# Start-up rework: the first modulation jobs and the first norm's square sum change engines, and the initial loads are reordered

A Trainium2 kernel in raw Bass, reviewed for correctness before it was run.

## The reference

~~~python
import jax, jax.numpy as jnp
from jax import lax
import numpy as np
D_MODEL = 1024
BATCH = 1
SEQ = 512
DEPTH = 2
N_MIXERS = 2
HEAD_DIM = 64
N_HEADS = D_MODEL // HEAD_DIM
DILATED_GROUPS = ((128, 1), (512, 4), (2048, 16))
N_GROUPS = len(DILATED_GROUPS)
ROPE_THETA = 500000.0
ROPE_DIM = HEAD_DIM // 4
BLK = 64
CONV_WIDTH = 3
FFN_HIDDEN = -(-8 * D_MODEL // (3 * 256)) * 256
NORM_EPS = 1e-6
NEG_INF = -1e30
kernel_name = "hybrid_dilated_attn_shortconv_adaln_encoder"
def rms_norm(x, g):
    xf = x.astype(jnp.float32)
    r = lax.rsqrt(jnp.mean(xf * xf, axis=-1, keepdims=True) + NORM_EPS)
    return (xf * r).astype(x.dtype) * g
def modulate(h, shift, scale):
    return h * (1 + scale) + shift
def rope_partial(x, pos):
    half = ROPE_DIM // 2
    inv = ROPE_THETA ** (-jnp.arange(half, dtype=jnp.float32) * (2.0 / ROPE_DIM))
    ang = pos.astype(jnp.float32)[:, None] * inv[None, :]
    cos = jnp.cos(ang)[None, :, None, :]
    sin = jnp.sin(ang)[None, :, None, :]
    xr = x[..., :ROPE_DIM].astype(jnp.float32)
    x1, x2 = xr[..., :half], xr[..., half:]
    rot = jnp.concatenate([x1 * cos - x2 * sin, x2 * cos + x1 * sin], axis=-1).astype(x.dtype)
    return jnp.concatenate([rot, x[..., ROPE_DIM:]], axis=-1)
def banded_window_attention(q, k, v, half_window):
    N, L, H, Dh = q.shape
    nb = -(-L // BLK)
    Lp = nb * BLK
    qb = jnp.pad(q, ((0, 0), (0, Lp - L), (0, 0), (0, 0))).reshape(N, nb, BLK, H, Dh)
    def neighbourhood(t):
        t = jnp.pad(t, ((0, 0), (BLK, Lp - L + BLK), (0, 0), (0, 0))).reshape(N, nb + 2, BLK, H, Dh)
        return jnp.concatenate([t[:, :-2], t[:, 1:-1], t[:, 2:]], axis=2)
    kb, vb = neighbourhood(k), neighbourhood(v)
    qpos = jnp.arange(nb)[:, None] * BLK + jnp.arange(BLK)[None, :]
    kpos = jnp.arange(nb)[:, None] * BLK - BLK + jnp.arange(3 * BLK)[None, :]
    kp = kpos[:, None, :]
    mask = (jnp.abs(qpos[:, :, None] - kp) <= half_window) & (kp >= 0) & (kp < L)
    s = jnp.einsum('nbqhd,nbkhd->nbhqk', qb, kb, preferred_element_type=jnp.float32) * (Dh ** -0.5)
    s = jnp.where(mask[None, :, None], s, NEG_INF)
    m = jnp.max(s, axis=-1, keepdims=True)
    p = jnp.exp(s - m)
    l = jnp.sum(p, axis=-1, keepdims=True)
    o = jnp.einsum('nbhqk,nbkhd->nbqhd', p.astype(v.dtype), vb, preferred_element_type=jnp.float32)
    o = o / jnp.transpose(l, (0, 1, 3, 2, 4))
    lse = jnp.transpose((m + jnp.log(l))[..., 0], (0, 1, 3, 2))
    o = o.reshape(N, Lp, H, Dh)[:, :L]
    lse = lse.reshape(N, Lp, H)[:, :L]
    return o, lse
def dilated_attention(q, k, v, dilation, half_window):
    B, S, H, Dh = q.shape
    L = S // dilation
    def split(t):
        return t.reshape(B, L, dilation, H, Dh).transpose(0, 2, 1, 3, 4).reshape(B * dilation, L, H, Dh)
    o, lse = banded_window_attention(split(q), split(k), split(v), half_window)
    o = o.reshape(B, dilation, L, H, Dh).transpose(0, 2, 1, 3, 4).reshape(B, S, H, Dh)
    lse = lse.reshape(B, dilation, L, H).transpose(0, 2, 1, 3).reshape(B, S, H)
    return o, lse
def dilated_mixture_mixer(h, w_qkv, w_o, pos):
    B, S, _ = h.shape
    qkv = (h @ w_qkv).reshape(B, S, N_GROUPS, 3, N_HEADS, HEAD_DIM)
    outs, lses = [], []
    for g, (window, dil) in enumerate(DILATED_GROUPS):
        q = rope_partial(qkv[:, :, g, 0], pos)
        k = rope_partial(qkv[:, :, g, 1], pos)
        o, lse = dilated_attention(q, k, qkv[:, :, g, 2], dil, window // (2 * dil))
        outs.append(o)
        lses.append(lse)
    wts = jax.nn.softmax(jnp.stack(lses, axis=0), axis=0)
    o = jnp.einsum('gbsh,gbshd->bshd', wts, jnp.stack(outs, axis=0))
    return o.reshape(B, S, D_MODEL).astype(h.dtype) @ w_o
def short_conv_mixer(h, w_in, conv_w, w_out):
    b_gate, c_gate, u = jnp.split(h @ w_in, 3, axis=-1)
    z = lax.conv_general_dilated(
        c_gate * u, conv_w[:, None, :], window_strides=(1,),
        padding=[((CONV_WIDTH - 1) // 2, (CONV_WIDTH - 1) // 2)],
        dimension_numbers=('NWC', 'WIO', 'NWC'), feature_group_count=D_MODEL)
    return (b_gate * z) @ w_out
def swiglu_ffn(h, w_in, w_out):
    g, u = jnp.split(h @ w_in, 2, axis=-1)
    return (jax.nn.silu(g) * u) @ w_out
def setup_inputs(seed: int = 0) -> dict:
    key = jax.random.key(seed)
    ks = jax.random.split(key, 16)
    D, F = D_MODEL, FFN_HIDDEN
    n_a = (DEPTH + N_MIXERS - 1) // N_MIXERS
    n_b = DEPTH // N_MIXERS
    nrm = lambda k, shape, fan: jax.random.normal(k, shape, jnp.float32) * (fan ** -0.5)
    return {
        "x": jax.random.normal(ks[0], (BATCH, SEQ, D), jnp.float32),
        "c": jax.random.normal(ks[1], (BATCH, D), jnp.float32),
        "attn_w_qkv": nrm(ks[2], (n_a, D, N_GROUPS * 3 * D), D),
        "attn_w_o": nrm(ks[3], (n_a, D, D), D),
        "conv_w_in": nrm(ks[4], (n_b, D, 3 * D), D),
        "conv_w": nrm(ks[5], (n_b, CONV_WIDTH, D), CONV_WIDTH),
        "conv_w_out": nrm(ks[6], (n_b, D, D), D),
        "ada_w": nrm(ks[7], (DEPTH, D, 6 * D), D),
        "ada_b": 0.02 * jax.random.normal(ks[8], (DEPTH, 6 * D), jnp.float32),
        "norm_mix_g": 1.0 + 0.02 * jax.random.normal(ks[9], (DEPTH, D), jnp.float32),
        "norm_ffn_g": 1.0 + 0.02 * jax.random.normal(ks[10], (DEPTH, D), jnp.float32),
        "ffn_w_in": nrm(ks[11], (DEPTH, D, 2 * F), D),
        "ffn_w_out": nrm(ks[12], (DEPTH, F, D), F),
        "final_g": 1.0 + 0.02 * jax.random.normal(ks[13], (D,), jnp.float32),
    }
def reference(x, c, attn_w_qkv, attn_w_o, conv_w_in, conv_w, conv_w_out, ada_w, ada_b,
              norm_mix_g, norm_ffn_g, ffn_w_in, ffn_w_out, final_g):
    pos = jnp.arange(x.shape[1], dtype=jnp.int32)
    cond = jax.nn.silu(c)
    for i in range(DEPTH):
        mod = (cond @ ada_w[i] + ada_b[i])[:, None, :]
        sh1, sc1, g1, sh2, sc2, g2 = jnp.split(mod, 6, axis=-1)
        h = modulate(rms_norm(x, norm_mix_g[i]), sh1, sc1)
        j = i // N_MIXERS
        if i % N_MIXERS == 0:
            y = dilated_mixture_mixer(h, attn_w_qkv[j], attn_w_o[j], pos)
        else:
            y = short_conv_mixer(h, conv_w_in[j], conv_w[j], conv_w_out[j])
        x = x + g1 * y
        h = modulate(rms_norm(x, norm_ffn_g[i]), sh2, sc2)
        x = x + g2 * swiglu_ffn(h, ffn_w_in[i], ffn_w_out[i])
    return rms_norm(x, final_g)
_drawn_inputs = setup_inputs
def setup_inputs(seed=0):
    import zlib
    import numpy as np
    out = dict(_drawn_inputs(seed))
    spreads = {}
    factors = {'norm_ffn_g': 2.885, 'norm_mix_g': 3.16, 'final_g': 2.779}
    for name, (base, spread) in spreads.items():
        noise = np.random.default_rng([zlib.crc32(name.encode()), seed]).standard_normal(out[name].shape)
        drawn = base * np.exp(spread * noise) if base else spread * noise
        out[name] = __import__('jax').numpy.asarray(drawn.astype(out[name].dtype))
    for name, factor in factors.items():
        out[name] = (out[name] * factor).astype(out[name].dtype)
    return out
~~~

## The kernel before

This version passed the check below.

Parts that the change does not touch are left out, as marked.

~~~python
from contextlib import ExitStack
import numpy as np
import concourse.bass as bass
from concourse import mybir
F32 = mybir.dt.float32
F32R = mybir.dt.float32r
ALU = mybir.AluOpType
ACT = mybir.ActivationFunctionType
AX_X = mybir.AxisListType.X
P = 128
D = 1024
S = 512
KT = D // P
F = 2816
FT = F // P
FH = FT // 2
DH = 64
GROUPS = 3
CLS = 4
EPS = 1e-6
SCALE = DH ** -0.5
NEG = -1e30
WIN = DH
WSTART = (0, 16, 48, 64)
HEAD_PAIRS = 4
BLOCKS = 8
SLAB = BLOCKS * P
RING = 3
HALF_SLABS = 36
WO0 = 2 * HALF_SLABS
FFN0 = WO0 + KT
FFN_SLABS = 2 * (2 * FH + FH)
CONV_IN = FFN0 + FFN_SLABS
CONV_OUT = CONV_IN + 3 * KT
FFN1 = CONV_OUT + KT
SLABS = FFN1 + FFN_SLABS
AJ = 512
ARING = 4
JOBS_START = 4
JOBS_L0 = 12
JOBS = 24
UNITS = 4 * 2 * CLS
STEPS = 6
TILE_UNIT = {(8 * i + 7) // STEPS - 1: i for i in range(6)}
ALONE = 8 * (HEAD_PAIRS - 1)
LAG = 2
FFO_SLAB = tuple((FH * m + FH - 1) // BLOCKS for m in range(KT))
V_BANK = ((0, 1, 2, 3), (4, 5, 0, 1), (2, 3, 4, 5))
CHUNKS_PAIR = ((0, 1), (2,), (3,), (4, 5), (6,), (7,))
CHUNKS_FFN = tuple(tuple(divmod(c, 8) for c in range(a, b)) for a, b in ((0, 6), (6, 11), (11, 16)))
LINKS_PAIR = 23
FFO_BANK = (0, 1, 2, 3, 4, 5, 4, 5)
# ... lines 53 to 55 left out
def encoder(nc, xT, cT, wstream, adaw, adab, gains, convw, masks, rope, ident, outT):
    with ExitStack() as ctx:
# ... lines 58 to 63 left out
        def sem(name):
            return ctx.enter_context(nc.semaphore(name))
# ... lines 66 to 71 left out
        aring = sb("ada_ring", [P, ARING, AJ])
        acc = sb("ada_acc", [P, 2, AJ])
        modv = sb("mod", [P, 12 * KT])
        bias = sb("ada_bias", [P, 12 * KT])
        cond = sb("cond", [P, KT])
        gain = sb("gains", [P, 5 * KT])
        aff = sb("mod_gain", [P, 4 * KT])
# ... lines 79 to 81 left out
        eps = sb("eps", [P, 1])
        std = sb("rms", [P, CLS])
        rstd = sb("rstd", [P, CLS])
        region = at[0]
        cosT = sb("cos", [P, S])
        sinT = sb("sin", [P, S])
        mask = sb("mask", [P, CLS, S + 2 * P])
        V = sb("v", [P, GROUPS, CLS, S])
# ... lines 90 to 110 left out
        zb = sb("conv_z", [P, S])
        sq = sb("squares", [P, KT, S])
        ssum = sb("square_sum", [P, S])
        xr = sb("x_rstd", [P, 2, S])
        assert at[0] <= nc.sbuf_usable_end, at[0]
        ps = ctx.enter_context(nc.psum_tensor("ps", [P, 8, 512], F32))
        flat = ps[:, :, :].rearrange("p b n -> p (b n)")
        MODB = 7
        SBANK, PTB, OB = 2, 4, 6
        NB = 6
        raw_in = [sem(f"raw_in{i}") for i in range(RING)]
        hi_ready = sem("hi_ready")
        lo_ready = sem("lo_ready")
        slab_done = sem("slab_done")
        ada_in = [sem(f"ada_in{i}") for i in range(ARING)]
        ada_acc = sem("ada_acc")
        ada_red = sem("ada_red")
        small_in = sem("small_in")
        tables_in = sem("tables_in")
        id_in = sem("id_in")
        x_in = sem("x_in")
        cond_ready = sem("cond_ready")
        setup = sem("setup")
        sq_ready = sem("sq_ready")
        ssum_ready = sem("ssum_ready")
        ssq_ready = sem("ssq_ready")
        std_ready = sem("std_ready")
        rstd_ready = sem("rstd_ready")
        xr_ready = sem("xr_ready")
        rb_ready = sem("rb_ready")
        part_sum = sem("part_sum")
        hhi_ready = sem("hhi_ready")
        h_ready = sem("h_ready")
        v_done = sem("v_done")
        v_act = sem("v_act")
        v_dve = sem("v_dve")
        rope_raw = sem("rope_raw")
        rope_read = sem("rope_read")
        q0_hi = sem("q0_hi")
        qk_ready = sem("qk_ready")
        s_done = sem("s_done")
        s_read = sem("s_read")
        exp_done = sem("exp_done")
# ... lines 154 to 170 left out
        def wblk(t, slot, b, n=P):
            return t[:, slot, b * P:b * P + n]
        def s_bank(u):
            return SBANK if u < ALONE or u % 2 else 0
        def classes(ap):
            return ap.rearrange("p (m r) -> p r m", r=CLS)
        U_WO, U_F0, U_CO = KT, 3 * KT, 4 * KT
        block = ctx.enter_context(nc.Block())
        @block.sync
        def _(sp):
            def load_slab(q, c):
                n = 3 * q + c
                if not (isinstance(n, int) and n < RING):
                    sp.wait_ge(lo_ready, n - 2)
                sp.dma_start(raw[:, c % RING, :], wstream[n]).then_inc(raw_in[c % RING], 16)
            def load_ada(job, k):
                if not (isinstance(job, int) and job == 0 and k < ARING):
                    sp.wait_ge(ada_acc, 8 * job + k - 3)
                sp.dma_start(aring[:, k % ARING, :], adaw[job, k]).then_inc(ada_in[k % ARING], 16)
            sp.dma_start(cond[:, :], cT).then_inc(small_in, 16)
            sp.dma_start(bias[:, :], adab).then_inc(small_in, 16)
            sp.dma_start(gain[:, :], gains).then_inc(small_in, 16)
            for job in range(JOBS_START):
                for k in range(8):
                    load_ada(job, k)
                    if job < 2 and k % 2:
                        t = 4 * job + k // 2
                        sp.dma_start(x[:, t, :], xT[:, t, :]).then_inc(x_in, 16)
                if job == 0:
                    sp.dma_start(idn[:, :], ident).then_inc(id_in, 16)
                if job == 1:
                    for n in range(RING):
                        load_slab(0, n)
            sp.dma_start(cw[:, :], convw).then_inc(tables_in, 16)
            sp.dma_start(cosT[:, :], rope[0]).then_inc(tables_in, 16)
            sp.dma_start(sinT[:, :], rope[1]).then_inc(tables_in, 16)
            sp.dma_start(mask[:, :, :], masks).then_inc(tables_in, 16)
            with sp.Fori(0, 2) as hf:
                with sp.Fori(0, 4) as i:
                    for c in range(3):
                        load_slab(hf * 12 + i + 1, c)
                with sp.Fori(0, 4) as pr:
                    for c in range(6):
                        for k in CHUNKS_PAIR[c]:
                            load_ada(JOBS_START + hf * 4 + pr, k)
                        load_slab(hf * 12 + pr * 2 + 5, c)
            sp.wait_ge(hid_lo, KT)
            sp.dma_start(x[:, :, :], xT).then_inc(x_in, 16)
            for m in range(KT):
                load_slab(WO0 // 3 + 1, m)
            for half in range(2):
                n0 = FFN0 + half * 3 * FH + RING
                with sp.Fori(0, 3) as i:
                    for t in range(3):
                        for jj, k in CHUNKS_FFN[t]:
                            load_ada(JOBS_L0 + half * 6 + i * 2 + jj, k)
                        for s in range(2):
                            load_slab(i * 2 + n0 // 3, n0 % 3 + 2 * t + s)
                n1 = n0 + 18
                with sp.Fori(0, 5) as i:
                    for c in range(3):
                        load_slab(i + n1 // 3, n1 % 3 + c)
            n0 = CONV_IN + RING
            trips, rest = divmod(SLABS - n0, 3)
            with sp.Fori(0, trips) as i:
                for c in range(3):
                    load_slab(i + n0 // 3, n0 % 3 + c)
            for c in range(rest):
                load_slab(trips + n0 // 3, n0 % 3 + c)
            for t in range(KT):
                sp.wait_ge(fin_ready, t + 1)
                sp.dma_start(outT[:, t, :], sq[:, t, :]).then_inc(out_done, 16)
            sp.wait_ge(out_done, 16 * KT)
        @block.gpsimd
        def _(pool):
            def low(q, c):
                n = 3 * q + c
                pool.wait_ge(hi_ready, n + 1)
                s = c % RING
                nc.gpsimd.tensor_tensor(wlo[:, s, :], raw[:, s, :], whi[:, s, :].bitcast(F32),
                                        ALU.subtract).then_inc(lo_ready, 1)
            for t in range(1, KT - 1):
                pool.wait_ge(sq_ready, t + 1)
                if t > 1:
                    pool.wait_ge(part_sum, t - 1)
                ins = nc.gpsimd.tensor_tensor(ssum[:, :], sq[:, 0, :] if t == 1 else ssum[:, :], sq[:, t, :], ALU.add)
                ins.then_inc(part_sum if t < KT - 2 else ssum_ready, 1)
            trips, rest = divmod(SLABS, 3)
            with pool.Fori(0, trips) as i:
                for c in range(3):
                    low(i, c)
            for c in range(rest):
                low(trips, c)
        @block.scalar
        def _(act):
            def high(q, c):
                n = 3 * q + c
                if isinstance(n, int):
                    if n >= SLABS:
                        return
                    if n >= RING:
                        act.wait_ge(slab_done, n - 2)
                else:
                    act.wait_ge(slab_done, n - 2)
                act.wait_ge(raw_in[c % RING], (q + c // RING) * 16 + 16)
                nc.scalar.copy(whi[:, c % RING, :], raw[:, c % RING, :]).then_inc(hi_ready, 1)
            def square(i, t, upd):
                if upd is None:
                    act.wait_ge(x_in, 16 * KT)
                else:
                    act.wait_ge(x_upd, upd + t + 1)
                nc.scalar.activation(sq[:, t, :], x[:, t, :], ACT.Square).then_inc(sq_ready, 1)
            def norm_out(i, vec):
                act.wait_ge(ssq_ready, i + 1)
                nc.scalar.activation(std[:, :], ps[:, NB, 0:CLS], ACT.Sqrt, bias=eps[:, 0:1],
                                     scale=1.0 / D).then_inc(std_ready, 1)
                if vec is None:
                    return
                for t in range(KT):
                    act.wait_ge(xr_ready, i * KT + t + 1)
                    nc.scalar.activation(hh[:, t, :], xr[:, t % 2, :], ACT.Identity,
                                         bias=modv[:, vec + t:vec + t + 1]).then_inc(hhi_ready, 1)
            act.wait_ge(small_in, 48)
            nc.scalar.activation(cond[:, :], cond[:, :], ACT.Silu).then_inc(cond_ready, 1)
            for t in range(KT):
                square(0, t, None)
            for n in range(RING):
                high(0, n)
            norm_out(0, SH1)
            with act.Fori(0, 2) as hf:
                for g in range(GROUPS):
                    for s in range(4):
                        high(hf * 12, 4 * g + s + RING)
                    for tt in (0, 1):
                        act.wait_ge(v_done, hf * 9 + 3 * g + tt + 1)
                        nc.scalar.copy(V[:, g, tt, :], ps[:, V_BANK[g][tt], :]).then_inc(v_act, 1)
                def tile_parts(pr, i):
                    e = pr % 2
                    if i < 2:
                        act.wait_ge(rope_raw, hf * 8 + 2 * pr + i + 1)
                    if i == 0:
# ... lines 312 to 323 left out
                def take_t(u):
                    if u % 4 == 0 and u:
                        act.wait_ge(pv_done, hf * 8 + u // 4)
                    act.wait_ge(pt_done, hf * UNITS + u + 1)
# ... lines 328 to 335 left out
                for i in range(6):
                    high(hf * 12, 12 + i + RING)
                    tile_parts(0, i)
                for u in range(UNITS + LAG):
                    pr, i = u // 8 + 1, TILE_UNIT.get(u % 8)
                    tile = i is not None and pr < HEAD_PAIRS
                    if u < UNITS:
                        probs(u)
                    if tile:
                        high(hf * 12, 12 + 6 * pr + i + RING)
                        tile_parts(pr, i)
                    if u >= LAG:
                        take_t(u - LAG)
                    if u % 8 == LAG and u > 8:
                        take_o(u // 8 - 1)
                take_o(HEAD_PAIRS - 1)
            for t in range(KT):
                act.wait_ge(o_ready, t + 1)
                nc.scalar.copy(hh[:, t, :], x[:, t, :]).then_inc(hid_hi, 1)
            for m in range(KT):
                high(WO0 // 3, m + RING)
                square(1, m, 0)
            def ffn(i, base, upd):
                norm_out(i, SH2 if i == 1 else L1 + SH2)
                for half in range(2):
                    n0 = base + half * 3 * FH
                    def gated(slabs, t):
                        act.wait_ge(slab_done, slabs)
                        nc.scalar.activation(gate[:, t % 3, :], ps[:, 2 * (t % 3), :],
                                             ACT.Silu).then_inc(gate_ready, 1)
                    with act.Fori(0, 3) as it:
                        for t in range(3):
                            gated(it * 6 + (n0 + 2 * t + 1), t)
                            for s in range(2):
                                high(it * 2 + n0 // 3, n0 % 3 + 2 * t + s + RING)
                    for t in range(9, FH):
                        gated(n0 + 2 * t + 1, t)
                        for s in range(2):
                            high(0, n0 + 2 * t + s + RING)
                    for s in range(FH):
                        high(0, n0 + 2 * FH + s + RING)
                        if half and s in FFO_SLAB:
                            square(i + 1, FFO_SLAB.index(s), upd + KT)
            ffn(1, FFN0, U_WO)
            norm_out(2, L1 + SH1)
            with act.Fori(0, KT // 2) as it:
                for t in range(2):
                    for s in range(3):
                        high(it * 2 + CONV_IN // 3, CONV_IN % 3 + 3 * t + s + RING)
                    act.wait_ge(slab_done, it * 6 + (CONV_IN + 3 * t + 2))
                    nc.scalar.copy(cbuf[:, t, :], ps[:, 3 * t + 1, :]).then_inc(cpy_ready, 1)
            for m in range(KT):
                high(0, CONV_OUT + m + RING)
                square(3, m, U_F0)
            ffn(3, FFN1, U_CO)
            norm_out(4, None)
        @block.vector
        def _(dve):
            step = {"base": 0, "n": 0}
            def link(ins):
                step["n"] += 1
                ins.then_inc(link_dve, 1)
                dve.wait_ge(link_dve, step["base"] + step["n"])
            def enter(reg, per):
                step["saved"] = step["base"] + step["n"]
                step["base"], step["n"], step["per"] = reg * per + step["saved"], 0, per
            def leave(trips):
                assert step["n"] == step["per"], step
                step["base"], step["n"] = step["saved"] + trips * step["per"], 0
            def ada_chunk(job, k, par):
                dve.wait_ge(ada_in[k % ARING], job * 32 + 16 * (k // ARING) + 16)
                src = aring[:, k % ARING, :]
                if k == 0:
                    if not (isinstance(job, int) and job < 2):
                        dve.wait_ge(ada_red, job - 1)
                    nc.vector.tensor_scalar(acc[:, par, :], src, cond[:, 0:1], None, ALU.mult).then_inc(ada_acc, 1)
                else:
                    dve.wait_ge(ada_acc, job * 8 + k)
                    nc.vector.scalar_tensor_tensor(out=acc[:, par, :], in0=src, scalar=cond[:, k:k + 1],
                                                   in1=acc[:, par, :],
                                                   op0=ALU.mult, op1=ALU.add).then_inc(ada_acc, 1)
            def mod_add(job, jobs):
                dve.wait_ge(ada_red, job + jobs)
                c = bass.ds(job * 4, 4 * jobs)
                link(nc.vector.tensor_tensor(modv[:, c], ps[:, MODB, c], bias[:, c], ALU.add))
            def add_square(i, t):
                if 0 < t < KT - 1:
                    dve.wait_ge(sq_ready, i * KT + t + 1)
                if t == 1:
                    link(nc.vector.tensor_tensor(ssum[:, :], sq[:, 0, :], sq[:, 1, :], ALU.add))
                elif 1 < t < KT - 2:
                    link(nc.vector.tensor_tensor(ssum[:, :], ssum[:, :], sq[:, t, :], ALU.add))
                elif t == KT - 2:
                    nc.vector.tensor_tensor(ssum[:, :], ssum[:, :], sq[:, t, :], ALU.add).then_inc(ssum_ready, 1)
            def norm(i, vec):
                if vec is not None:
                    a = slice(KT * i, KT * i + KT)
                    sc = slice(vec, vec + KT)
                    link(nc.vector.scalar_tensor_tensor(out=aff[:, a], in0=modv[:, sc], scalar=1.0,
                                                        in1=gain[:, KT * i:KT * i + KT],
                                                        op0=ALU.add, op1=ALU.mult))
                dve.wait_ge(std_ready, i + 1)
                nc.vector.reciprocal(rstd[:, :], std[:, :]).then_inc(rstd_ready, 1)
                dve.wait_ge(rb_ready, i + 1)
                for t in range(KT):
                    if vec is None:
                        nc.vector.scalar_tensor_tensor(out=sq[:, t, :], in0=x[:, t, :],
                                                       scalar=gain[:, KT * i + t:KT * i + t + 1],
                                                       in1=ps[:, NB, :], op0=ALU.mult,
                                                       op1=ALU.mult).then_inc(fin_ready, 1)
                        continue
                    if i * KT + t >= 2:
                        dve.wait_ge(h_ready, i * KT + t - 1)
                    nc.vector.scalar_tensor_tensor(out=xr[:, t % 2, :], in0=x[:, t, :],
                                                   scalar=aff[:, KT * i + t:KT * i + t + 1], in1=ps[:, NB, :],
                                                   op0=ALU.mult, op1=ALU.mult).then_inc(xr_ready, 1)
                    if t:
                        low_h(i, t - 1, vec - KT)
                if vec is not None:
                    low_h(i, KT - 1, vec - KT)
            def low_h(i, t, vec):
                dve.wait_ge(hhi_ready, i * KT + t + 1)
                nc.vector.scalar_tensor_tensor(out=hl[:, t, :], in0=xr[:, t % 2, :], scalar=modv[:, vec + t:vec + t + 1],
                                               in1=hh[:, t, :].bitcast(F32), op0=ALU.add,
                                               op1=ALU.subtract).then_inc(h_ready, 1)
            nc.vector.memset(eps[:, :], EPS)
            nc.vector.memset(ones[:, :], 1.0).then_inc(setup, 1)
            dve.wait_ge(cond_ready, 1)
            for job in range(JOBS_START):
                for k in range(8):
                    ada_chunk(job, k, job % 2)
            mod_add(0, JOBS_START)
            norm(0, SC1)
            dve.wait_ge(h_ready, KT)
            for e in (0, 1):
                for b in (0, 1):
                    r = slice(DH * (1 - b), DH * (1 - b) + DH)
                    for a in ("hi", "lo"):
                        nc.vector.memset(q0[e, a, b][r, :].bitcast(F32), 0.0).then_inc(setup, 1)
                    for g in (1, 2):
                        nc.vector.memset(qg[e, g, b][r, :], 0.0).then_inc(setup, 1)
            swap = [(j + 8) % 16 if j < 16 else j for j in range(32)]
            with dve.Fori(0, 2) as hf:
                enter(hf, HEAD_PAIRS * LINKS_PAIR)
                for g in range(GROUPS):
                    for tt in (2, 3):
                        if tt == 2:
                            dve.wait_ge(v_done, hf * 9 + 3 * g + 3)
                        else:
                            dve.wait_ge(slab_done, hf * HALF_SLABS + 4 * g + 4)
                        nc.vector.tensor_copy(V[:, g, tt, :], ps[:, V_BANK[g][tt], :]).then_inc(v_dve, 1)
                def chunks(pr, i):
                    for k in CHUNKS_PAIR[i]:
                        ada_chunk(hf * 4 + (JOBS_START + pr), k, pr % 2)
                def rotate(pr, i):
                    g, is_k, e = i // 2, i % 2, pr % 2
                    dve.wait_ge(slab_done, hf * HALF_SLABS + (12 + 6 * pr + i + 1))
                    if i == 1 or i == 2:
                        dve.wait_ge(q0_hi, hf * 12 + (3 * pr + (2 if i == 1 else 3)))
                    if pr == 0 and i == 0:
                        dve.wait_ge(tables_in, 64)
                    nc.vector.tensor_tensor(ropeA[:, :], ps[:, i % 2, :], cosT[:, :],
# ... lines 498 to 502 left out
                    if g == 0:
                        nc.vector.tensor_tensor(ropeA[:, :], ropeA[:, :], ropeB[:, :],
                                                ALU.add).then_inc(rope_raw, 1)
                        if is_k:
                            dve.wait_ge(q0_hi, hf * 12 + (3 * pr + 3))
                            link(nc.vector.tensor_tensor(k0l[e][:, :], ropeA[:, :], k0h[e][:, :].bitcast(F32),
                                                         ALU.subtract))
                        else:
                            for b in (0, 1):
                                r = slice(DH * b, DH * b + DH)
# ... lines 513 to 518 left out
                    elif is_k:
                        ins = nc.vector.tensor_tensor(kg[e, g][:, :].rearrange("p (r m) -> p r m", r=CLS),
                                                      classes(ropeA[:, :]), classes(ropeB[:, :]), ALU.add)
                        if g == 2:
                            ins.then_inc(qk_ready, 1)
                        else:
                            link(ins)
                    else:
                        for b in (0, 1):
                            r = slice(DH * b, DH * b + DH)
                            link(nc.vector.tensor_tensor(
                                qg[e, g, b][r, :].rearrange("p (r m) -> p r m", r=CLS),
                                classes(ropeA[r, :]), classes(ropeB[r, :]), ALU.add))
                def masked(u):
                    dve.wait_ge(s_done, hf * UNITS + (u + 1))
                    nc.vector.memset(turn[:, u % 4:u % 4 + 1], 0.0)
                    nc.vector.tensor_tensor_reduce(
                        Sb[:, u % 3, :], flat[:, s_bank(u) * 512:s_bank(u) * 512 + 768], mask[:, u % 4, :],
                        -SCALE, 3e38, ALU.add, ALU.min, nmax[:, u % 4:u % 4 + 1]).then_inc(s_read, 1)
                def normalise(u):
                    dve.wait_ge(exp_done, hf * UNITS + (u + 1))
                    link(nc.vector.reciprocal(rden[:, u % 4:u % 4 + 1], den[:, u % 4:u % 4 + 1]))
                    nc.vector.tensor_scalar(Sb[:, u % 3, :], Sb[:, u % 3, :], rden[:, u % 4:u % 4 + 1],
                                            None, ALU.mult).then_inc(prob_ready, 1)
                def take_t(u):
                    if u % 4 == 0 and u:
# ... lines 545 to 572 left out
            def residual(src, gvec, m):
                nc.vector.scalar_tensor_tensor(out=x[:, m, :], in0=src, scalar=modv[:, gvec + m:gvec + m + 1],
                                               in1=x[:, m, :], op0=ALU.mult, op1=ALU.add).then_inc(x_upd, 1)
            for m in range(KT):
                dve.wait_ge(slab_done, WO0 + m + 1)
# ... lines 578 to 650 left out
            norm(4, None)
        @block.tensor
        def _(pe):
            def passes(out, w_hi, w_lo, a_hi, a_lo, first, last):
                nc.tensor.matmul(out, w_hi, a_hi, start=first, stop=False)
                nc.tensor.matmul(out, w_hi, a_lo, start=False, stop=False)
                return nc.tensor.matmul(out, w_lo, a_hi, start=False, stop=last)
            def slab(q, c):
                pe.wait_ge(lo_ready, 3 * q + c + 1)
                return c % RING
            def project(q, c, bank, ah=hh, al=hl, tiles=None):
                s = slab(q, c)
                for k in range(KT):
                    if tiles is not None:
                        pe.wait_ge(tiles[0], tiles[1] + k + 1)
                    last = passes(ps[:, bank, :], wblk(whi, s, k), wblk(wlo, s, k), ah[:, k, :], al[:, k, :],
                                  k == 0, k == KT - 1)
                last.then_inc(slab_done, 1)
            def project_two(q, c, bank, ready):
                for s in range(2):
                    slab(q, c + s)
                for k in range(KT):
                    pe.wait_ge(h_ready, ready + k + 1)
                    for s in range(2):
                        i = (c + s) % RING
                        last = passes(ps[:, bank + s, :], wblk(whi, i, k), wblk(wlo, i, k), hh[:, k, :], hl[:, k, :],
                                      k == 0, k == KT - 1)
                        if k == KT - 1:
                            last.then_inc(slab_done, 1)
            def reduce_ada(job, par):
                pe.wait_ge(ada_acc, job * 8 + 8)
                for c in range(AJ // P):
                    last = nc.tensor.matmul(ps[:, MODB, bass.ds(job * 4 + c, 1)], acc[:, par, c * P:c * P + P],
                                            ones[:, 0:1], start=True, stop=True)
                last.then_inc(ada_red, 1)
            def mean_square(i):
                pe.wait_ge(ssum_ready, i + 1)
                for t in range(CLS):
                    nc.tensor.matmul(ps[:, NB, t:t + 1], ssum[:, t * P:t * P + P], ones[:, 0:1],
                                     start=(t == 0), stop=False)
                pe.wait_ge(sq_ready, KT * (i + 1))
                for t in range(CLS):
                    last = nc.tensor.matmul(ps[:, NB, t:t + 1], sq[:, KT - 1, t * P:t * P + P], ones[:, 0:1],
                                            start=False, stop=(t == CLS - 1))
                last.then_inc(ssq_ready, 1)
                pe.wait_ge(rstd_ready, i + 1)
                for t in range(CLS):
                    last = nc.tensor.matmul(ps[:, NB, t * P:t * P + P], rstd[:, t:t + 1].to_broadcast([P, P]), idn[:, :],
                                            start=(t == 0), stop=(t == CLS - 1))
                last.then_inc(rb_ready, 1)
            def values(hf, n):
                pr, head = divmod(n, 2)
                units = hf * UNITS + (4 * n + 4)
                pe.wait_ge(pt0_ready, units * 2)
                pe.wait_ge(pt12_ready, units)
                if head == 0 and pr:
                    pe.wait_ge(o_ready, hf * 4 + pr)
                rows = slice(DH * head, DH * head + DH)
                cols = slice(pr * P + DH * head, pr * P + DH * head + DH)
                for g in (1, 2):
                    for r in range(CLS):
                        nc.tensor.matmul(ps[rows, OB, r * P:r * P + P], V[:, g, r, cols], PT12[:, g - 1, r, :],
                                         start=(g == 1 and r == 0), stop=False)
                out = ps[rows, OB, :].rearrange("p (r m) -> p r m", r=CLS)
                for t in range(CLS):
                    last = nc.tensor.matmul(out[:, :, WSTART[t]:WSTART[t] + WIN], V[:, 0, t, cols], PT0[:, t, :, :],
                                            start=False, stop=(t == CLS - 1))
                last.then_inc(pv_done, 1)
            pe.wait_ge(setup, 1)
            for job in range(JOBS_START):
                reduce_ada(job, job % 2)
            pe.wait_ge(id_in, 16)
            mean_square(0)
            with pe.Fori(0, 2) as hf:
                for g in range(GROUPS):
                    for s in range(4):
                        sl = slab(hf * 12, 4 * g + s)
                        for tt in range(CLS):
                            if s == 0 and (g == 2 or (g == 1 and tt > 1)):
                                copied, n = (v_act, 2 * g + tt - 3) if tt > 1 else (v_dve, tt + 1)
                                pe.wait_ge(copied, hf * 6 + n)
                            for kk in range(2):
                                k = 2 * s + kk
                                if g == 0 and tt == 0:
                                    pe.wait_ge(h_ready, k + 1)
                                tok = slice(tt * P, tt * P + P) if g == 0 else slice(tt, S, CLS)
                                wh = whi[:, sl, kk * 512:kk * 512 + 512]
                                wl = wlo[:, sl, kk * 512:kk * 512 + 512]
                                out = ps[:, V_BANK[g][tt], :]
                                nc.tensor.matmul(out, hh[:, k, tok], wh, start=(k == 0), stop=False)
                                nc.tensor.matmul(out, hh[:, k, tok], wl, start=False, stop=False)
                                last = nc.tensor.matmul(out, hl[:, k, tok], wh, start=False, stop=(k == KT - 1))
                            if s == 3 and tt < 3:
                                last.then_inc(v_done, 1)
                        last.then_inc(slab_done, 1)
                def steps(first, last):
                    for step in range(first, last):
                        tile, k = divmod(step, KT)
                        c, bank = 12 + tile, tile % 2
                        if k == 0:
                            if tile >= 2:
                                pe.wait_ge(rope_read, hf * 24 + (tile - 1))
                            else:
                                pe.wait_ge(v_dve, hf * 6 + 4)
                            slab(hf * 12, c)
                        ins = passes(ps[:, bank, :], wblk(whi, c % RING, k), wblk(wlo, c % RING, k), hh[:, k, :],
                                     hl[:, k, :], k == 0, k == KT - 1)
                        if k == KT - 1:
                            ins.then_inc(slab_done, 1)
                def scores(u):
                    pr, head, r = u // 8, u // 4 % 2, u % 4
# ... lines 762 to 774 left out
                    out = ps[:, bank, :]
                    nc.tensor.matmul(out, q0[e, "hi", head][:, rs], k0h[e][:, :], start=True, stop=False)
                    nc.tensor.matmul(out, q0[e, "lo", head][:, rs], k0h[e][:, :], start=False, stop=False)
                    nc.tensor.matmul(out, q0[e, "hi", head][:, rs], k0l[e][:, :], start=False, stop=True)
                    for g in (1, 2):
                        last = nc.tensor.matmul(ps[:, bank + 1, (g - 1) * P:g * P], qg[e, g, head][:, rs],
                                                kg[e, g][:, rs], start=True, stop=True)
                    last.then_inc(s_done, 1)
                def transpose(u):
                    n = hf * UNITS + u
# ... lines 785 to 788 left out
                    for b in range(6):
                        o = PTB * 512 + b * P
                        last = nc.tensor.transpose(flat[:, o:o + P], Sb[:, u % 3, b * P:b * P + P], idn[:, :])
                    last.then_inc(pt_done, 1)
                pair_steps = 6 * KT
                steps(0, pair_steps)
# ... lines 795 to 813 left out
            def ffn(i, base, layer, upd):
                mean_square(i)
                for half in range(2):
# ... lines 817 to 835 left out
                    for b in range(FH * KT):
# ... lines 837 to 846 left out
                        if k == FH - 1 and m < KT - 1:
                            last.then_inc(ffo_done, 1)
                        if b % BLOCKS == BLOCKS - 1:
                            last.then_inc(slab_done, 1)
            ffn(1, FFN0, 0, U_WO)
            mean_square(2)
# ... lines 853 to 918 left out
def kernel(x, c, attn_w_qkv, attn_w_o, conv_w_in, conv_w, conv_w_out, ada_w, ada_b, norm_mix_g, norm_ffn_g,
# ... lines 920 to 941 left out
    args = [nc.dram_tensor(k, v.shape, mybir.dt.from_np(v.dtype), kind="ExternalInput").ap() for k, v in arrays.items()]
    args.append(nc.dram_tensor("outT", (P, KT, S), F32, kind="ExternalOutput").ap())
# ... lines 944 to 947 left out
~~~

## The change

The first four adaLN jobs move from a VectorE multiply-add chain to TensorE. Each streamed weight chunk is the stationary operand, the conditioning column is the moving one, and eight chunks accumulate directly in bank `MODB`. VectorE, now free, sums the squares of the first norm in place of GpSimd, and the mean square and reciprocal root run before the last start-up job so that their latency hides behind its loads. The first weight slabs are loaded later and the ScalarE rounding of slabs is interleaved with the norm output, so the modulation stream gets the DMA queue first.

~~~diff
--- before.py
+++ after.py
@@ -137,9 +137,8 @@
         std_ready = sem("std_ready")
         rstd_ready = sem("rstd_ready")
         xr_ready = sem("xr_ready")
         rb_ready = sem("rb_ready")
-        part_sum = sem("part_sum")
         hhi_ready = sem("hhi_ready")
         h_ready = sem("h_ready")
         v_done = sem("v_done")
         v_act = sem("v_act")
@@ -195,13 +194,14 @@
                     load_ada(job, k)
                     if job < 2 and k % 2:
                         t = 4 * job + k // 2
                         sp.dma_start(x[:, t, :], xT[:, t, :]).then_inc(x_in, 16)
+                    if job == JOBS_START - 1 and k == 3:
+                        load_slab(0, 0)
                 if job == 0:
                     sp.dma_start(idn[:, :], ident).then_inc(id_in, 16)
-                if job == 1:
-                    for n in range(RING):
-                        load_slab(0, n)
+            for n in range(1, RING):
+                load_slab(0, n)
             sp.dma_start(cw[:, :], convw).then_inc(tables_in, 16)
             sp.dma_start(cosT[:, :], rope[0]).then_inc(tables_in, 16)
             sp.dma_start(sinT[:, :], rope[1]).then_inc(tables_in, 16)
             sp.dma_start(mask[:, :, :], masks).then_inc(tables_in, 16)
@@ -248,14 +248,8 @@
                 pool.wait_ge(hi_ready, n + 1)
                 s = c % RING
                 nc.gpsimd.tensor_tensor(wlo[:, s, :], raw[:, s, :], whi[:, s, :].bitcast(F32),
                                         ALU.subtract).then_inc(lo_ready, 1)
-            for t in range(1, KT - 1):
-                pool.wait_ge(sq_ready, t + 1)
-                if t > 1:
-                    pool.wait_ge(part_sum, t - 1)
-                ins = nc.gpsimd.tensor_tensor(ssum[:, :], sq[:, 0, :] if t == 1 else ssum[:, :], sq[:, t, :], ALU.add)
-                ins.then_inc(part_sum if t < KT - 2 else ssum_ready, 1)
             trips, rest = divmod(SLABS, 3)
             with pool.Fori(0, trips) as i:
                 for c in range(3):
                     low(i, c)
@@ -279,25 +273,27 @@
                     act.wait_ge(x_in, 16 * KT)
                 else:
                     act.wait_ge(x_upd, upd + t + 1)
                 nc.scalar.activation(sq[:, t, :], x[:, t, :], ACT.Square).then_inc(sq_ready, 1)
-            def norm_out(i, vec):
+            def root(i):
                 act.wait_ge(ssq_ready, i + 1)
                 nc.scalar.activation(std[:, :], ps[:, NB, 0:CLS], ACT.Sqrt, bias=eps[:, 0:1],
                                      scale=1.0 / D).then_inc(std_ready, 1)
-                if vec is None:
-                    return
-                for t in range(KT):
+            def norm_out(i, vec, tiles=range(KT)):
+                for t in tiles:
                     act.wait_ge(xr_ready, i * KT + t + 1)
                     nc.scalar.activation(hh[:, t, :], xr[:, t % 2, :], ACT.Identity,
                                          bias=modv[:, vec + t:vec + t + 1]).then_inc(hhi_ready, 1)
             act.wait_ge(small_in, 48)
             nc.scalar.activation(cond[:, :], cond[:, :], ACT.Silu).then_inc(cond_ready, 1)
             for t in range(KT):
                 square(0, t, None)
-            for n in range(RING):
-                high(0, n)
-            norm_out(0, SH1)
+            root(0)
+            high(0, 0)
+            norm_out(0, SH1, range(4))
+            high(0, 1)
+            norm_out(0, SH1, range(4, KT))
+            high(0, 2)
             with act.Fori(0, 2) as hf:
                 for g in range(GROUPS):
                     for s in range(4):
                         high(hf * 12, 4 * g + s + RING)
@@ -355,8 +351,9 @@
             for m in range(KT):
                 high(WO0 // 3, m + RING)
                 square(1, m, 0)
             def ffn(i, base, upd):
+                root(i)
                 norm_out(i, SH2 if i == 1 else L1 + SH2)
                 for half in range(2):
                     n0 = base + half * 3 * FH
                     def gated(slabs, t):
@@ -376,8 +373,9 @@
                         high(0, n0 + 2 * FH + s + RING)
                         if half and s in FFO_SLAB:
                             square(i + 1, FFO_SLAB.index(s), upd + KT)
             ffn(1, FFN0, U_WO)
+            root(2)
             norm_out(2, L1 + SH1)
             with act.Fori(0, KT // 2) as it:
                 for t in range(2):
                     for s in range(3):
@@ -387,9 +385,9 @@
             for m in range(KT):
                 high(0, CONV_OUT + m + RING)
                 square(3, m, U_F0)
             ffn(3, FFN1, U_CO)
-            norm_out(4, None)
+            root(4)
         @block.vector
         def _(dve):
             step = {"base": 0, "n": 0}
             def link(ins):
@@ -405,18 +403,19 @@
             def ada_chunk(job, k, par):
                 dve.wait_ge(ada_in[k % ARING], job * 32 + 16 * (k // ARING) + 16)
                 src = aring[:, k % ARING, :]
                 if k == 0:
-                    if not (isinstance(job, int) and job < 2):
-                        dve.wait_ge(ada_red, job - 1)
                     nc.vector.tensor_scalar(acc[:, par, :], src, cond[:, 0:1], None, ALU.mult).then_inc(ada_acc, 1)
                 else:
                     dve.wait_ge(ada_acc, job * 8 + k)
                     nc.vector.scalar_tensor_tensor(out=acc[:, par, :], in0=src, scalar=cond[:, k:k + 1],
                                                    in1=acc[:, par, :],
                                                    op0=ALU.mult, op1=ALU.add).then_inc(ada_acc, 1)
             def mod_add(job, jobs):
-                dve.wait_ge(ada_red, job + jobs)
+                if isinstance(job, int) and job == 0:
+                    dve.wait_ge(ada_acc, 8 * jobs)
+                else:
+                    dve.wait_ge(ada_red, job + (jobs - JOBS_START))
                 c = bass.ds(job * 4, 4 * jobs)
                 link(nc.vector.tensor_tensor(modv[:, c], ps[:, MODB, c], bias[:, c], ALU.add))
             def add_square(i, t):
                 if 0 < t < KT - 1:
@@ -426,17 +425,20 @@
                 elif 1 < t < KT - 2:
                     link(nc.vector.tensor_tensor(ssum[:, :], ssum[:, :], sq[:, t, :], ALU.add))
                 elif t == KT - 2:
                     nc.vector.tensor_tensor(ssum[:, :], ssum[:, :], sq[:, t, :], ALU.add).then_inc(ssum_ready, 1)
+            def inverse(i):
+                dve.wait_ge(std_ready, i + 1)
+                nc.vector.reciprocal(rstd[:, :], std[:, :]).then_inc(rstd_ready, 1)
             def norm(i, vec):
                 if vec is not None:
                     a = slice(KT * i, KT * i + KT)
                     sc = slice(vec, vec + KT)
                     link(nc.vector.scalar_tensor_tensor(out=aff[:, a], in0=modv[:, sc], scalar=1.0,
                                                         in1=gain[:, KT * i:KT * i + KT],
                                                         op0=ALU.add, op1=ALU.mult))
-                dve.wait_ge(std_ready, i + 1)
-                nc.vector.reciprocal(rstd[:, :], std[:, :]).then_inc(rstd_ready, 1)
+                if i:
+                    inverse(i)
                 dve.wait_ge(rb_ready, i + 1)
                 for t in range(KT):
                     if vec is None:
                         nc.vector.scalar_tensor_tensor(out=sq[:, t, :], in0=x[:, t, :],
@@ -459,12 +461,11 @@
                                                in1=hh[:, t, :].bitcast(F32), op0=ALU.add,
                                                op1=ALU.subtract).then_inc(h_ready, 1)
             nc.vector.memset(eps[:, :], EPS)
             nc.vector.memset(ones[:, :], 1.0).then_inc(setup, 1)
-            dve.wait_ge(cond_ready, 1)
-            for job in range(JOBS_START):
-                for k in range(8):
-                    ada_chunk(job, k, job % 2)
+            for t in range(KT):
+                add_square(0, t)
+            inverse(0)
             mod_add(0, JOBS_START)
             norm(0, SC1)
             dve.wait_ge(h_ready, KT)
             for e in (0, 1):
@@ -716,12 +717,20 @@
                     last = nc.tensor.matmul(out[:, :, WSTART[t]:WSTART[t] + WIN], V[:, 0, t, cols], PT0[:, t, :, :],
                                             start=False, stop=(t == CLS - 1))
                 last.then_inc(pv_done, 1)
             pe.wait_ge(setup, 1)
+            pe.wait_ge(cond_ready, 1)
+            pe.wait_ge(id_in, 16)
             for job in range(JOBS_START):
-                reduce_ada(job, job % 2)
-            pe.wait_ge(id_in, 16)
-            mean_square(0)
+                if job == JOBS_START - 1:
+                    mean_square(0)
+                for k in range(8):
+                    pe.wait_ge(ada_in[k % ARING], job * 32 + 16 * (k // ARING) + 16)
+                    for c in range(AJ // P):
+                        col = job * 4 + c
+                        last = nc.tensor.matmul(ps[:, MODB, col:col + 1], aring[:, k % ARING, c * P:c * P + P],
+                                                cond[:, k:k + 1], start=(k == 0 and c == 0), stop=(k == 7))
+                    last.then_inc(ada_acc, 1)
             with pe.Fori(0, 2) as hf:
                 for g in range(GROUPS):
                     for s in range(4):
                         sl = slab(hf * 12, 4 * g + s)
~~~

## The check

The check is the build for the chip, then a run in the instruction-level simulator with its race detector on. The run must end, and the outputs must be finite and agree with the reference within bounds. The ways it can end:

A. it passes
B. a data race: two accesses to the same memory (SBUF, PSUM or DRAM) that nothing orders, a PSUM bank conflict among them
C. a semaphore race: a wait that different increments can meet, or an increment or clear that is not ordered with a wait and can change what the wait sees
D. deadlock or hang: instructions wait on each other for ever, whether the build finds the cycle, the simulator stops, or the run times out
E. NaN or inf turns up in an output or on the way
F. wrong values: finite, but they differ from the reference by more than the check allows
G. a read of memory that was never written or still holds another tile's data, or an access out of bounds
H. the build refuses the kernel: no space, an operand or instruction that the hardware rules do not allow, or a check of the builder such as low-precision accumulation
I. the chip stops the program with an error

## The review, before the run

**Start-up cycle, highest risk.** The `ada_acc` increments for jobs 0 to 3 moved from VectorE to TensorE, so everything TensorE waits for before its first chunk now gates the SP queue. TensorE's prefix is `pe.wait_ge(setup, 1)`, `pe.wait_ge(cond_ready, 1)`, `pe.wait_ge(id_in, 16)`.
- `setup` comes from the VectorE memset of `ones`, which waits for nothing.
- `cond_ready` comes from the ScalarE Silu after `small_in` reaches 48. Those three loads are the first on SP.
- `id_in` comes only from `sp.dma_start(idn[:, :], ident).then_inc(id_in, 16)`. It stands under `if job == 0:` after the whole `for k in range(8)` loop of job 0.

SP in order, job 0:
- k = 0 to 3 pass without a wait, since `k < ARING`. The x tiles 0 and 1 go out after k = 1 and k = 3.
- k = 4 executes `sp.wait_ge(ada_acc, 8 * job + k - 3)`, which is `ada_acc >= 1`.
- The first `ada_acc` increment is TensorE's `last.then_inc(ada_acc, 1)` for job 0, k = 0. That instruction is behind the `id_in` wait.
- The only other incrementer is VectorE's `ada_chunk`. It is now called only in later phases, and VectorE is itself held in `add_square(0, 1)`.

So SP waits for TensorE's first chunk with the identity load still unissued, and TensorE waits for the identity before its first chunk. ScalarE stops at `x_in >= 128` with only 32 arriving. VectorE stops at `sq_ready >= 2`, and GpSimd at `hi_ready >= 1`. No engine can break the cycle.

The old order was safe. VectorE drove `ada_acc` without the identity, and TensorE waited on `id_in` only after its four reductions. In start-up the identity is needed only inside `mean_square`. Waiting just before that call, or loading `idn` ahead of the job loop, removes the cycle.

**Rest of start-up, supposing that wait were moved.**
- `load_ada(3, 3)` waits for `ada_acc >= 24`, which jobs 0 to 2 supply. `load_slab(0, 0)` follows, so `mean_square(0)` needs nothing later from SP.
- `root(0)` precedes `high(0, 0)` on ScalarE, and `inverse(0)` precedes `mod_add` on VectorE. The chain ssq, std, rstd, rb closes.
- `mod_add(0, 4)` waits for `ada_acc >= 32`: 4 jobs of 8 increments, all from TensorE. Later jobs start at 32, so `job * 8 + k` still counts correctly.
- `ada_red` loses four increments, and `job + (jobs - JOBS_START)` subtracts the same four.
- Ring reuse: the increment sits on the fourth matmul of a chunk, and matmuls complete in order, so the slot is free at `8 * job + k - 3`.

**PSUM.** `start=(k == 0 and c == 0)` clears the written-bits of the whole `MODB` bank; the Trainium skill's PSUM page says that data stay. Columns c = 1 to 3 overwrite at k = 0 and accumulate afterwards. Finished jobs' columns are kept. `mean_square` uses bank 6, so it does not disturb bank 7.

**Square sum.** VectorE adds t = 1 to 5 with `link` and t = 6 signals `ssum_ready` once. Tile 7 enters through the second matmul set. The order matches that of later norms. Dropping `part_sum` leaves no use of it in the visible code.

**Second doubtful place.** `ada_chunk` lost `dve.wait_ge(ada_red, job - 1)`, which protected `acc[:, par, :]` from being overwritten while `reduce_ada(job - 2)` reads it. Any remaining order must come through other semaphores in the pair and FFN loops, partly omitted here. A race there is possible, but the run would have to get past start-up first.

**Build.** The new matmul has a 128x128 stationary operand and a [128, 1] moving one, the same shapes as `reduce_ada`. Nothing looks refusable.

**Numerics.** The products are plain matmuls accumulated in fp32. This raises no concern.

Least trust: `pe.wait_ge(id_in, 16)` ahead of the job loop, against the position of the `idn` load.

A 2%, B 2%, C 1%, D 92%, E 0.5%, F 1%, G 0.5%, H 0.5%, I 0.5%.
Forecast: D.

## The result

The version deadlocked.

~~~text
DeadlockException: Deadlock detected!
simulate(): machine quiescent with 19 timeline(s) still parked — deadlock:
  core 0 I-10299: parked on DeviceAcquire { device: Engine { engine: Activation, component: WAIT_STAGE }, role: OTHER, parts: DeviceParts { mask: 65535, mode: 0 } }
  core 0 I-127: parked on SemWait { wait: SyncWait { sync_type: semaphore, id: 110, ant_name: Some("ada_acc"), wait_mode: sem_ge_imm, wait_value: Some(1), wait_reg: None }, receive_overhead_ns: 0 }
  core 0 I-2337: parked on SemWait { wait: SyncWait { sync_type: semaphore, id: 118, ant_name: Some("sq_ready"), wait_mode: sem_ge_imm, wait_value: Some(2), wait_reg: None }, receive_overhead_ns: 7 }
  core 0 I-2339: parked on DeviceAcquire { device: Engine { engine: DVE, component: WAIT_STAGE }, role: OTHER, parts: DeviceParts { mask: 65535, mode: 0 } }
  core 0 I-4734: parked on SemWait { wait: SyncWait { sync_type: semaphore, id: 114, ant_name: Some("id_in"), wait_mode: sem_ge_imm, wait_value: Some(16), wait_reg: None }, receive_overhead_ns: 12 }
  core 0 I-933: parked on SemWait { wait: SyncWait { sync_type: semaphore, id: 103, ant_name: Some("hi_ready"), wait_mode: sem_ge_reg, wait_value: None, wait_reg: Some("Pool_tmp_930") }, receive_overhead_ns: 35 }
  core 0 I-935: parked on DeviceAcquire { device: Engine { engine: Pool, component: WAIT_STAGE }, role: OTHER, parts: DeviceParts { mask: 65535, mode: 0 } }
  core 0 I-951: parked on SemWait { wait: SyncWait { sync_type: semaphore, id: 115, ant_name: Some("x_in"), wait_mode: sem_ge_imm, wait_value: Some(128), wait_reg: None }, receive_overhead_ns: 8 }
  core 0 I-953: parked on DeviceAcquire { device: Engine { engine: Activation, component: WAIT_STAGE }, role: OTHER, parts: DeviceParts { mask: 65535, mode: 0 } }
  core 0 I-955: parked on DeviceAcquire { device: Engine { engine: Activation, component: WAIT_STAGE }, role: OTHER, parts: DeviceParts { mask: 65535, mode: 0 } }
  core 0 I-957: parked on DeviceAcquire { device: Engine { engine: Activation, component: WAIT_STAGE }, role: OTHER, parts: DeviceParts { mask: 65535, mode: 0 } }
  core 0 I-959: parked on DeviceAcquire { device: Engine { engine: Activation, component: WAIT_STAGE }, role: OTHER, parts: DeviceParts { mask: 65535, mode: 0 } }
  core 0 I-961: parked on DeviceAcquire { device: Engine { engine: Activation, component: WAIT_STAGE }, role: OTHER, parts: DeviceParts { mask: 65535, mode: 0 } }
  core 0 I-963: parked on DeviceAcquire { device: Engine { engine: Activation, component: WAIT_STAGE }, role: OTHER, parts: DeviceParts { mask: 65535, mode: 0 } }
[cut]
~~~

## The repair

A later version passed the same check. Against the failing version:

~~~diff
--- before.py
+++ after.py
@@ -713,28 +713,29 @@
                         nc.tensor.matmul(ps[rows, OB, r * P:r * P + P], V[:, g, r, cols], PT12[:, g - 1, r, :],
                                          start=(g == 1 and r == 0), stop=False)
                 out = ps[rows, OB, :].rearrange("p (r m) -> p r m", r=CLS)
                 for t in range(CLS):
                     last = nc.tensor.matmul(out[:, :, WSTART[t]:WSTART[t] + WIN], V[:, 0, t, cols], PT0[:, t, :, :],
                                             start=False, stop=(t == CLS - 1))
                 last.then_inc(pv_done, 1)
             pe.wait_ge(setup, 1)
             pe.wait_ge(cond_ready, 1)
-            pe.wait_ge(id_in, 16)
             for job in range(JOBS_START):
                 if job == JOBS_START - 1:
+                    pe.wait_ge(id_in, 16)
                     mean_square(0)
                 for k in range(8):
                     pe.wait_ge(ada_in[k % ARING], job * 32 + 16 * (k // ARING) + 16)
                     for c in range(AJ // P):
                         col = job * 4 + c
                         last = nc.tensor.matmul(ps[:, MODB, col:col + 1], aring[:, k % ARING, c * P:c * P + P],
-                                                cond[:, k:k + 1], start=(k == 0 and c == 0), stop=(k == 7))
+                                                cond[:, k:k + 1], start=(k == 0 and c == 0),
+                                                stop=(k == 7 and c == AJ // P - 1))
                     last.then_inc(ada_acc, 1)
             with pe.Fori(0, 2) as hf:
                 for g in range(GROUPS):
                     for s in range(4):
                         sl = slab(hf * 12, 4 * g + s)
                         for tt in range(CLS):
                             if s == 0 and (g == 2 or (g == 1 and tt > 1)):
                                 copied, n = (v_act, 2 * g + tt - 3) if tt > 1 else (v_dve, tt + 1)
                                 pe.wait_ge(copied, hf * 6 + n)
~~~

## Which parts matter

Each of these was run through the same check:

- only the part of the repair at lines 731 to 731 (from `cond[:, k:k + 1], start=(k == 0 and c == 0), stop=(k == 7))`) of the failing version: deadlocked, as before

## Why

**The fault.** It is a cycle between the SP queue and TensorE in the first modulation job. TensorE begins with these lines:

`pe.wait_ge(setup, 1)`
`pe.wait_ge(cond_ready, 1)`
`pe.wait_ge(id_in, 16)`

Only after them does it enter `for job in range(JOBS_START)`, where `last.then_inc(ada_acc, 1)` stands.

On SP the only load that raises `id_in` is `sp.dma_start(idn[:, :], ident).then_inc(id_in, 16)`. It stands under `if job == 0:`, after the whole `for k in range(8)` loop of that job.

**SP in code order, job 0.**
- k = 0 to 3 skip the wait, because `job == 0 and k < ARING`. Two x tiles go out, after k = 1 and k = 3.
- k = 4 reaches `sp.wait_ge(ada_acc, 8 * job + k - 3)`, which is 0 + 4 - 3 = 1.
- The `idn` load comes later in SP's program, after k = 7.

SP therefore waits for `ada_acc` to reach 1. The first increment belongs to TensorE's chunk 0, which lies behind TensorE's wait for `id_in`. The load that would end that wait lies behind SP's wait.

The message shows both ends: I-127 parked on `ada_acc` with value 1, and I-4734 parked on `id_in` with value 16.

**The other parked engines follow.**
- ScalarE waits for `x_in` at 128, but only 2 tiles × 16 = 32 can arrive.
- VectorE waits for `sq_ready` at 2, which ScalarE would supply.
- GpSimd waits on `hi_ready`, also from ScalarE.

From where it is parked, none of them can raise `ada_acc` or `id_in`.

**Why the earlier version ran.** VectorE made the `ada_acc` increments and did not need the identity. TensorE waited for `id_in` only after its start-up reductions. The change moved the increments of jobs 0 to 3 to TensorE and put the identity wait in front of them.

**The repair.** It deletes the early wait and puts `pe.wait_ge(id_in, 16)` just before `mean_square(0)`, in the last start-up job. The start-up code uses `idn` first inside `mean_square`.

TensorE can now run chunk 0 once `setup` and `cond_ready` are raised and `ada_in[0]` reaches 16, from a load SP issues before its first wait. SP's four waits in job 0, for values 1 to 4, are then met, and the identity load goes out. TensorE asks for it only after 24 chunks. The cycle is gone and the identity is still guarded before its use, so this is a cure and does not merely quiet the check.

**The other line.** The repair also changes `stop=(k == 7)` to `stop=(k == 7 and c == AJ // P - 1)`, so that only the last matmul in the bank's shared group carries the flag. Run alone, this part deadlocked as before, so it does nothing for this fault.

**Not settled.** The moved wait by itself was not run. Whether the check would also have objected to the old `stop` once start-up got through is therefore not shown. Only the two parts together are known to pass.

## On a chip

The same hang is to be expected on a chip, because SP and TensorE would each wait on a semaphore that only the other's later instructions lead to raising. This rests on the code's order, and on the Trainium skill's page "Debugging Trainium Hangs", which lists unsatisfiable semaphore waits among the causes of hangs; no run on a chip is shown.

## The review in hindsight

The review was right. The deciding step was to list everything in front of TensorE's first `ada_acc` increment and place each supplier in SP's program: "SP waits for TensorE's first chunk with the identity load still unissued, and TensorE waits for the identity before its first chunk." Its predicted stops for ScalarE (`x_in`), VectorE (`sq_ready` at 2) and GpSimd (`hi_ready`) all appear in the message. Its first proposed fix is the wait move in the repair.

There are two limits. The PSUM paragraph examined `start=(k == 0 and c == 0)` but did not remark on `stop=(k == 7)`, which puts the flag on four matmuls of one shared group. The repair changes that flag, though no run shows that it had to.

The suspicion about the removed `dve.wait_ge(ada_red, job - 1)` is not borne out. The repair leaves it removed, and that version passed with the race detector on. The review rated it only as possible, so the forecast did not suffer.

## What to carry to other kernels

When the work that frees a ring's slots moves to another engine, list every wait that engine passes before its first release. For each one, find the instruction that raises the semaphore and check that it neither stands behind a load that needs a freed slot nor waits for one, directly or through other engines. Here the ring held four chunks, and the identity load stood behind the eighth. Put a wait for a table just before its first use, not at the head of an engine's program.
